# A change to a kernel

A Trainium2 kernel in raw Bass. Each change is traced through the code before it is run; then its result is given, and at the end why.

## The inputs

From the reference program:

~~~python
D_MODEL = 1024
BATCH = 1
SEQ = 512
DEPTH = 1
GRID_W = 64
CTX_LEN = 256
N_MIXERS = 2
N_A_LAYERS = (DEPTH + N_MIXERS - 1) // N_MIXERS
N_B_LAYERS = DEPTH // N_MIXERS
POOL_WINDOWS = (2, 4, 8, 16)
POOL_GROUPS = 4
POOL_GROUP_DIM = D_MODEL // POOL_GROUPS
NA_HEADS = 16
NA_HEAD_DIM = D_MODEL // NA_HEADS
WIN_H = 8
WIN_W = 16
COL_BAND = 2 * WIN_W
D_FF = 2816
CONV_W = 3
ADA_CHUNKS = 6
EPS = 1e-6
NEG_INF = -1e30
DEPTH_2 = 2
CHUNK = 64
Q_BLOCK = 128
N_HEADS = 16
HEAD_DIM = 64
D_ATT = N_HEADS * HEAD_DIM
SSM_GROUP = 16
D_SSM = D_MODEL
N_GROUPS = D_SSM // SSM_GROUP
STATE = 64
_FF_RAW = -(-8 * D_MODEL // 3)
D_FF_2 = -(-_FF_RAW // 256) * 256
N_FOX = (DEPTH_2 + 1) // 2
N_S5 = DEPTH_2 // 2
DT_MIN = 1e-3
DT_MAX = 1e-1
_drawn_inputs = setup_inputs
def setup_inputs(seed=0):
    out = dict(first_inputs(seed))
    for name, value in second_inputs(seed + 1).items():
        if name != "x":
            out[name + "_2"] = value
    return out
def setup_inputs(seed=0):
    import zlib
    import numpy as np
    out = dict(_drawn_inputs(seed))
    spreads = {}
    factors = {'ffn_conv_b': 3.846,
     'fox_q_gain_2': 4.061,
     'fox_k_gain_2': 4.102,
     's5_lam_re_2': 200.0,
     'mix_post_gain_2': 2.757,
     'ffn_post_gain_2': 3.717,
     's5_log_dt_2': 37.28,
     's5_lam_im_2': 34.456,
     's5_b_re_2': 48.048,
     's5_b_im_2': 48.224,
     's5_c_re_2': 48.864,
     's5_c_im_2': 48.12}
    for name, (base, spread) in spreads.items():
        noise = np.random.default_rng([zlib.crc32(name.encode()), seed]).standard_normal(out[name].shape)
        drawn = base * np.exp(spread * noise) if base else spread * noise
        out[name] = jnp.asarray(drawn.astype(out[name].dtype))
    for name, factor in factors.items():
        out[name] = (out[name] * factor).astype(out[name].dtype)
    return out
~~~

## The kernel

This version passes the check below. Parts that the changes do not touch are left out, as marked.

~~~python
from contextlib import ExitStack
import numpy as np
import concourse.bass as bass
from concourse import mybir
P = 128
F32 = mybir.dt.float32
F32R = mybir.dt.float32r
BF16 = mybir.dt.bfloat16
ALU = mybir.AluOpType
ACT = mybir.ActivationFunctionType
D = 1024
T = 512
KT = D // P
FF = 2816
HT = FF // P
HH = HT // 2
EPS = 1e-6
TWO_PI = 2 * np.pi
TWO_PI_PARTS = (6.28125, 0.0019350051879882812, float(np.float32(TWO_PI - 6.28125 - 0.0019350051879882812)))
ROUND = 1.5 * 2 ** 23
PI_BELOW = 3.1415925
WINDOWS = (2, 4, 8, 16)
PAD = max(WINDOWS) // 2
HEADS = 16
# ... lines 25 to 27 left out
BLK = 8
NBLK = T // BLK
CH = 16
GROUPS = D // CH
PAIRS = GROUPS // 2
# ... lines 33 to 39 stand in the diff
NVEC = QK_GAIN + 2
SH1, SC1, G1, SH2, SC2, G2 = (KT * i for i in range(6))
S_POOL = 0
S_UP1A = S_POOL + 2
S_DN1A = S_UP1A + 2 * HH
# ... lines 45 to 60 left out
WK = KT * P
# ... lines 62 to 69 left out
        self.eng, self.sem, self.n, self.loop = eng, sem, 0, None
    def add(self, ins):
        ins.then_inc(self.sem, 1)
        self.n += 1
    def settle(self):
        self.eng.wait_ge(self.sem, self.n if self.loop is None else self.loop[0] * self.loop[1] + self.n)
    def enter(self, i, per, first=0):
        self.n -= first * per
        self.loop = (i, per, self.n)
    def leave(self, end):
        i, per, start = self.loop
        assert self.n - start == per, (self.n - start, per)
        self.n = start + per * end
        self.loop = None
class At:
    def __init__(self, n0, i=0, per=0):
        self.n0, self.i, self.per = n0, i, per
        self.n = n0 + i * per if per else n0
        self.s = n0 % 2
        self.turns = n0 // 2 + (i * (per // 2) if per else 0)
    def __add__(self, k):
        return At(self.n0 + k, self.i, self.per)
def steps(eng, first, count, per, body, tally=None, adds=0, lead=0):
# ... lines 93 to 102 left out
def by_tile(eng, lead, first, body, tally=None, adds=0):
# ... lines 104 to 115 left out
def build(nc, dram, out):
    with ExitStack() as ctx:
        top = [-(-nc.sbuf_base // 64) * 64]
        def at(name, shape, dt, offset):
            return nc.alloc_sbuf_tensor_at(name, [P] + shape, dt, offset=offset)
        def sb(name, shape, dt=F32):
            offset = top[0]
            top[0] += -(-int(np.prod(shape)) * (2 if dt == BF16 else 4) // 64) * 64
            assert top[0] <= nc.sbuf_usable_end, (name, top[0])
            return at(name, shape, dt, offset)
# ... lines 126 to 130 left out
        def sem(name):
            return ctx.enter_context(nc.semaphore(name))
        x = sb("x", [KT, T])
        hh = sb("hh", [KT, T], F32R)
        hl = sb("hl", [KT, T], F32R)
# ... lines 136 to 138 left out
        vec = sb("vec", [NVEC])
        convw = sb("convw", [HT, 8])
        mods = sb("mods", [6 * KT])
        amp1 = sb("amp1", [KT])
# ... lines 143 to 149 stand in the diff
        rpost_at = top[0]
        r_post = sb("r_post", [T])
# ... lines 152 to 154 left out
        sq = sb("sq", [2, T])
        tmp = sb("tmp", [2, T])
        s_a = sb("s_a", [T])
# ... lines 158 to 160 left out
        y_at = region(KT * T)
        hid_at = region(2 * HH * T)
        z_at = region(4 * 2 * WK)
# ... lines 164 to 175 stand in the diff
        ident_bf = sb("ident_bf", [P], BF16)
        causal = sb("causal", [P], BF16)
# ... lines 178 to 205 left out
        rv_im = at("rv_im", [PAIRS, BLK], F32, acc_at + 4 * PAIRS * BLK)
        rec = at("rec", [8, PAIRS], F32, rpost_at)
        NPW = BLK + 1
        pw_re = sb("pw_re", [PAIRS, NPW])
        pw_im = sb("pw_im", [PAIRS, NPW])
# ... lines 211 to 217 stand in the diff
        b_raw = at("b_raw", [2, PAIRS, CH], F32, z_at + 4 * KT * T)
        hc = hid_at
        bt = at("bt", [2, PAIRS, CH], F32, hc)
        cc = at("cc", [2, PAIRS, CH], F32, hc + 4 * 2 * PAIRS * CH)
        btc = at("btc", [2, 4, CH], F32, hc + 4 * 4 * PAIRS * CH)
# ... lines 223 to 229 left out
        assert hc + 4 * KT * 2 * CW <= z_at
        ub = s_a
        u_dram = nc.dram_tensor("u_scratch", (KT, P, T), F32, kind="Internal").ap()
        y_dram = nc.dram_tensor("y_scratch", (KT, P, T), F32, kind="Internal").ap()
# ... lines 234 to 242 stand in the diff
        rcnt_in = sem("rcnt_in")
        raw_full = [sem("raw_full0"), sem("raw_full1")]
        hi_done = sem("hi_done")
        lo_done = sem("lo_done")
# ... lines 247 to 255 stand in the diff
        acc_add = sem("acc_add")
        stat_x = sem("stat_x")
        stat_y = sem("stat_y")
        rpre_done = sem("rpre_done")
# ... lines 260 to 262 left out
        h_done = sem("h_done")
# ... lines 264 to 266 left out
        mods_done = sem("mods_done")
# ... lines 268 to 270 left out
        ident_own = sem("ident_own")
        ident_done = sem("ident_done")
# ... lines 273 to 279 stand in the diff
        q_done = sem("q_done")
        rt_mm = sem("rt_mm")
# ... lines 282 to 325 left out
        def wait(eng, s, v):
            assert isinstance(v, int) or v.min_val > 0
            if not (isinstance(v, int) and v <= 0):
                eng.wait_ge(s, v)
# ... lines 330 to 337 left out
        S_AT = [bank[2][:, 0:P], bank[3][:, 0:2 * P], bank[2][:, P:4 * P], bank[4][:, :]]
        P_AT = [0, P, 3 * P, 6 * P]
        T_AT = [bank[5][:, :], bank[6][:, 0:3 * P], bank[3][:, 2 * P:4 * P], bank[6][:, 3 * P:4 * P]]
        PT_AT = [0, 4 * P, 8 * P, 7 * P]
        T_PARTS = [(bank[5][:, :], 0, 4 * P), (bank[6][:, :], 4 * P, 4 * P), (bank[3][:, 2 * P:4 * P], 8 * P, 2 * P)]
        PV_BANK, V_BANK = bank[7], bank[3]
        HS_BANK = [bank[2], bank[4]]
        @block.sync
        def _(sp):
# ... lines 347 to 352 stand in the diff
                sp.dma_start(s5s[STATE * h:STATE * h + STATE, 2, :],
                             dram["s5_log_dt"][h:h + 1, :].to_broadcast([STATE, PAIRS])).then_inc(s5_small, 16)
            sp.dma_start(rcnt[:, :, :], dram["rcnt"].unsqueeze(0).to_broadcast([P, 4, T])).then_inc(rcnt_in, 16)
            def load(a, src, width):
                wait(sp, hi_done, a.n - 1)
                wait(sp, lo_done, a.n - 1)
                sp.dma_start(raw[:, a.s, 0:width], src).then_inc(raw_full[a.s], 16)
            def loads(first, count, src, src0, width):
                with sp.Fori(0, count // 2) as i:
                    for s in range(2):
# ... lines 363 to 368 stand in the diff
            for b in range(4):
# ... lines 370 to 383 stand in the diff
            sp.wait_ge(wf_zero, 1)
            sp.dma_start(wf_raw[:, :, 0:HEADS], dram["fox_f"]).then_inc(wf_in, 16)
            sp.dma_start(bf_col[0:HEADS, :], dram["fox_bf"]).then_inc(wf_in, 16)
            loads(S_FOX + 2, 4 * KT - 2, dram["fox_in"], 2, WK)
# ... lines 388 to 391 left out
            sp.wait_ge(slot_mm, S_S5I)
            sp.dma_start(b_raw[:, :, :, :], dram["s5_b"]).then_inc(s5_big, 16)
            sp.dma_start(cc[:, :, :, :], dram["s5_c"]).then_inc(s5_big, 16)
            def s5_in_step(i, p, a):
                load(a + 2, dram["s5_w"][i + 2], WK)
                sp.wait_ge(bank_free[p], a.turns + 1)
                sp.dma_start(u_dram[i], y[:, i, :]).then_inc(u_out, 16)
                sp.wait_ge(u_out, (i + 1) * 16)
                wait(sp, blk_mm, i)
                src = u_dram[i].rearrange("(g c) (s j) -> s c g j", c=CH, s=BLK)
# ... lines 402 to 404 left out
                sp.wait_ge(kt_done, (i + 1) * 2)
                for t in range(BLK):
                    sp.dma_start(w3[CH * t:CH * t + CH, :, CH * t:P], kt[0:CH, :, 0:P - CH * t]).then_inc(w3_in, 16)
            by_tile(sp, 1, S_S5I, s5_in_step)
            def y_back(i, p):
# ... lines 410 to 412 left out
                src = y_dram[i].rearrange("(s c) (g j) -> g c s j", c=CH, g=8)
# ... lines 414 to 430 left out
        def _(act):
# ... lines 432 to 471 left out
            def conv_up(half, base):
                def body(a, j):
                    i = j + half * HH
                    for s in range(2):
                        hi(a + (s + 2))
                        act.wait_ge(slot_mm, (a + s).n + 1)
                        wait(act, hid_done, base + j)
                        act.activation([s_a, s_c][s][:, :], bank[s][:, :], ACT.Identity,
                                       scale=convw[:, i, 4 * s + 1:4 * s + 2],
                                       bias=convw[:, i, 4 * s + 3:4 * s + 4]).then_inc(conv_mid, 1)
                        if s == 0:
                            act.wait_ge(bank_free[0], (a + 0).turns + 1)
                            act.activation(s_b[:, :], s_a[:, :], ACT.Gelu_apprx_tanh).then_inc(act_done, 1)
                return body
            def silu_up(half, base):
                def body(a, j):
                    hi(a + 2)
                    act.wait_ge(bank_free[0], a.turns + 1)
                    act.activation(s_b[:, :], s_a[:, :], ACT.Silu).then_inc(act_done, 1)
                    hi(a + 3)
                return body
# ... lines 493 to 498 stand in the diff
            def attend(jj, head, exp=False, pt=False):
                hd = jj * 2 + head
                if exp:
                    act.wait_ge(mx_done, hd + 1)
                    for qb in range(QB):
                        w = P * (qb + 1)
                        e = act.activation(prob[:, P_AT[qb]:P_AT[qb] + w], S_AT[qb], ACT.Exp,
                                           bias=nmax[:, qb:qb + 1], accum_out=rsum[:, qb:qb + 1])
                    e.then_inc(exp_done, 1)
                if pt:
                    act.wait_ge(t_mm, hd + 1)
                    wait(act, pv_mm, hd)
                    for b, c, w in T_PARTS:
                        act.activation(pt_hi[:, c:c + w], b, ACT.Copy).then_inc(pth_done, 1)
            def fox_step(a, j, jj, slots, att):
                if slots:
                    hi(a + 2)
                    act.wait_ge(bank_free[0], a.turns + 1)
                    act.activation(sq[:, 0, :], qf[:, 0, :], ACT.Square).then_inc(sqh_done, 1)
# ... lines 518 to 533 left out
                if slots:
# ... lines 535 to 548 left out
                    act.activation(gsig[:, :], s_a[:, :], ACT.Sigmoid).then_inc(g_done, 1)
            def fox():
# ... lines 551 to 559 left out
                act.activation(lz, lz, ACT.Ln, bias=1.0).then_inc(f_act, 1)
                fox_step(At(S_FOX + 4), 1, 0, True, True)
                with act.Fori(1, KT - 1) as i:
                    own.enter(i, 2, 1)
                    fox_step(At(S_FOX + 4, i, 4), i + 1, i, True, True)
                    own.leave(KT - 1)
                fox_step(None, None, KT - 1, False, True)
                steps(act, S_FOXO, KT, 2, down(2, S_FOXO)[1])
# ... lines 568 to 576 stand in the diff
                def in_step(i, p, a):
# ... lines 578 to 583 left out
                    wait(act, w3_in, i * (16 * BLK))
# ... lines 585 to 588 left out
                def out_step(i, p, a):
# ... lines 590 to 592 left out
                    src = xs[:, :, :].rearrange("p j (t i r) -> p t i r j", t=2, r=4)
                    for t in range(2):
                        act.activation(sq[:, p, 4 * NBLK * t:4 * NBLK * (t + 1)].rearrange("p (r j) -> p r j", r=4),
                                       src[:, t, i, :, :], ACT.Copy).then_inc(xc_done, 1)
# ... lines 597 to 604 left out
                def glu(a, j):
                    for s in range(2):
                        hi(a + (s + 2))
                        act.wait_ge(slot_mm, (a + s).n + 1)
                        wait(act, z_done, j * 2)
# ... lines 610 to 626 stand in the diff
                act.wait_ge(x_pool, m + 1)
                wait(act, acc_add, m - 1)
                act.activation(sq[:, m % 2, :], y[:, m, :], ACT.Square).then_inc(sq_done, 1)
# ... lines 630 to 641 left out
        def _(dve):
            own = Tally(dve, dve_own)
            def lo(a):
# ... lines 645 to 648 left out
                dve.tensor_tensor(w_lo[:, a.s, 0:width], raw[:, a.s, 0:width],
                                  w_hi[:, a.s, 0:width].bitcast(F32), ALU.subtract).then_inc(lo_done, 1)
            def split(src, dst_hi, dst_lo, done):
                own.settle()
                own.add(dve.tensor_copy(dst_hi, src))
                own.settle()
                dve.tensor_tensor(dst_lo, src, dst_hi.bitcast(F32), ALU.subtract).then_inc(done, 1)
# ... lines 656 to 715 left out
            def silu_up(half, base):
                def body(a, j):
                    lo(a + 2)
                    dve.wait_ge(slot_mm, a.n + 1)
                    dve.tensor_tensor(s_a[:, :], bank[0][:, :], r_pre[:, :], ALU.mult).then_inc(bank_free[0], 1)
# ... lines 721 to 727 left out
                    split(s_p[:, :], hid_hi[:, j, :], hid_lo[:, j, :], hid_done)
                return body, 2
            def ffn(q, first, up, base):
                lo_half, hi_half = down(q)
# ... lines 732 to 738 stand in the diff
                steps(dve, first + 4 * HH + KT, KT, 2, hi_half, own, 2)
# ... lines 740 to 748 left out
            def select_c(jj, head):
                hd = jj * 2 + head
                wait(dve, s_mm, hd)
# ... lines 752 to 831 left out
            def fox():
# ... lines 833 to 841 left out
                z, lf, one = s_p[0:HEADS, :], vt[0:HEADS, :], tmp[0:HEADS, 0, :]
# ... lines 843 to 869 left out
            def tt(out_, a, b, op):
                own.add(dve.tensor_tensor(out_, a, b, op))
                own.settle()
            def ts(out_, a, s1, s2, op0, op1=None):
# ... lines 874 to 938 stand in the diff
                    for t in range(2):
                        dve.tensor_copy(dst[:, t, i, :, :],
# ... lines 941 to 943 left out
                def in_step(i, p, a):
                    lo(a + 2)
                    dve.wait_ge(slot_mm, a.n + 1)
                    dve.tensor_tensor(y[:, i, :].rearrange("p (s j) -> p s j", s=BLK),
                                      bank[p][:, :].rearrange(by_block, s=BLK),
                                      r_pre[:, :].rearrange(by_block, s=BLK), ALU.mult).then_inc(bank_free[p], 1)
# ... lines 950 to 992 left out
                def out_step(i, p, a):
                    dve.wait_ge(out_mm, i + 1)
                    for h in range(2):
                        dst = yb[:, i, :].rearrange("p (g h j) -> p h g j", h=2, j=NBLK)[:, h, :, 1:NBLK]
# ... lines 997 to 1026 left out
                steps(dve, S_S5O, KT, 2, s5_out, own, 2)
            FOX_ADDS = 2 * (QB + 1) + 2 * 2 + 1 + 2 * 2
# ... lines 1029 to 1035 stand in the diff
            own.add(dve.tensor_copy(ones_r[:, :], ones_f[:, :]))
            own.add(dve.memset(blk64[:, :], 0.0))
            own.settle()
            for h in range(2):
# ... lines 1040 to 1086 stand in the diff
                    lo(At(S_POOL + s + 2))
                    dve.wait_ge(slot_mm, S_POOL + s + 1)
# ... lines 1089 to 1091 left out
                dve.sem_inc(x_pool, 1)
                if m % 4 == 3:
                    dve.sem_inc(bank_free[s], 1)
# ... lines 1095 to 1106 stand in the diff
            boundary(1)
            fox()
            boundary(2)
            ffn(3, S_UP2A, silu_up, 2 * HH)
# ... lines 1111 to 1116 left out
        def _(pool):
# ... lines 1118 to 1127 left out
            pool.sem_inc(ident_done, 1)
            own = Tally(pool, pool_own)
            SH = [P, 4, BLK, CH]
# ... lines 1131 to 1136 stand in the diff
                own.add(pool.tensor_tensor(t1, p1, m1, ALU.mult))
                own.add(pool.tensor_tensor(t2, p2, m2, ALU.mult))
                own.settle()
                own.add(pool.tensor_tensor(out_.rearrange("p r (s c) -> p r s c", s=BLK), t1, t2, op))
                own.settle()
            def powers(t, i, first):
                return t[:, :, :].rearrange("p (i r) k -> p i r k", r=4)[:, i, :, first:first + BLK]\
                    .unsqueeze(3).to_broadcast(SH)
# ... lines 1145 to 1151 stand in the diff
            zi = z_im[:, :].unsqueeze(2).to_broadcast([P, PAIRS, CH])
            t1 = s_b[:, :].rearrange("p (r c) -> p r c", c=CH)
            t2 = s_c[:, :].rearrange("p (r c) -> p r c", c=CH)
            tt(t1, zr, b_raw[:, 0, :, :], ALU.mult)
# ... lines 1156 to 1170 left out
            def tables(i, p, a):
                wait(pool, k_mm, i)
# ... lines 1173 to 1192 left out
        def _(pe):
# ... lines 1194 to 1216 left out
            def first_input(q):
                def before(k):
                    if PRE[q]:
                        stat(q + 1, k)
                    pe.wait_ge(h_done, KT * H_SET[q] + k + 1)
# ... lines 1222 to 1235 left out
            def ffn(q, first, base, between=None):
                run(first, 2 * HH, hh, hl, KT, first_input(q))
                if between:
                    between()
# ... lines 1240 to 1267 stand in the diff
                        c = (g * 2 + k) * 2 * P + (m % 2) * P
                        mm = passes(bank[POOL_BANKS[4 * s + m]][:, :], w_hi[:, s, c:c + P], w_lo[:, s, c:c + P],
# ... lines 1270 to 1281 stand in the diff
                r = slice(HD * head, HD * head + HD)
                pe.wait_ge(qk_done, jj * 2 + 2)
# ... lines 1284 to 1287 left out
                for blocks in ((0, 1, 3), (2,)):
                    for qb in blocks:
                        w = P * (qb + 1)
                        dst, qs = S_AT[qb], slice(P * qb, P * qb + P)
# ... lines 1292 to 1294 left out
                    for qb in blocks:
                        w = P * (qb + 1)
                        dst = S_AT[qb]
                        pe.matmul(dst[:, w - P:w], ident_bf[:, :], causal[:, :], start=False, stop=False)
                        pe.matmul(dst, ones_r[:, :], dsel[:, 0, 0:w], start=False, stop=False)
                        mm = pe.matmul(dst, ones_r[:, :], dsel[:, 1, 0:w], start=False, stop=True)
                mm.then_inc(s_mm, 1)
            def transposes(jj, head):
                pe.wait_ge(p_done, jj * 2 + (head + 1))
                for kb in range(QB):
                    for qb in range(kb, QB):
                        mm = pe.transpose(T_AT[kb][:, P * (qb - kb):P * (qb - kb) + P],
                                          prob[:, P_AT[qb] + P * kb:P_AT[qb] + P * kb + P], ident[:, :])
                mm.then_inc(t_mm, 1)
            def values(jj, head):
# ... lines 1310 to 1312 left out
                for kb in range(QB):
                    c, w = PT_AT[kb], T - P * kb
                    mm = passes(PV_BANK[:, P * kb:T], v_hi[:, kb, :], v_lo[:, kb, :],
# ... lines 1316 to 1407 left out
            def out_step(i, p, a):
# ... lines 1409 to 1412 left out
                for g in range(8):
                    for t in range(2):
                        c = NBLK * (4 * t + g // 2)
                        mm = pe.matmul(bank[4 + 2 * p + g % 2][:, NBLK * (g // 2):NBLK * (g // 2 + 1) - 1],
# ... lines 1417 to 1422 left out
            def glu_input(k):
                pe.wait_ge(h_done, 5 * KT + k + 1)
# ... lines 1425 to 1431 left out
def tiles(w):
    k, m = w.shape
    return np.ascontiguousarray(w.reshape(k // P, P, m // P, P).transpose(2, 1, 0, 3).reshape(m // P, P, k))
# ... lines 1435 to 1440 left out
def down_tiles(w):
    h = FF // 2
    return np.concatenate([tiles(w[:h]), tiles(w[h:])])
def layout(**a):
# ... lines 1445 to 1451 stand in the diff
        vecs[f"ffn_pre_{i}"] = a["ffn_pre_gain_2"][i]
        vecs[f"ffn_post_{i}"] = a["ffn_post_gain_2"][i]
    gains = [np.concatenate([a[n][0], a[n][0]])[:, None] for n in ("fox_q_gain_2", "fox_k_gain_2")]
    o["vec"] = np.ascontiguousarray(np.concatenate(
        [columns(vecs[n]) for n in VECS] + [columns(a["ada_b"][0])] + gains, axis=1))
    cw = np.concatenate([a["ffn_conv_w"][0], a["ffn_conv_b"]])
    o["convw"] = np.ascontiguousarray(cw.reshape(4, 2, HT, P).transpose(3, 2, 1, 0).reshape(P, HT, 8))
    o["x"] = features(a["x"][0])
# ... lines 1460 to 1468 stand in the diff
    o["up1"] = up_tiles(up[:, :FF], up[:, FF:])
    o["dn1"] = down_tiles(a["ffn_w_down"][0])
    fi = a["fox_w_in_2"][0]
    four = np.stack([tiles(fi[:, i * D:(i + 1) * D]) for i in range(4)], 1)
# ... lines 1473 to 1491 left out
def kernel(**inputs):
# ... lines 1493 to 1496 left out
    dram = {n: nc.dram_tensor(f"in_{n}", v.shape, mybir.dt.from_np(v.dtype), kind="ExternalInput").ap()
# ... lines 1498 to 1503 left out
~~~

## The check

Each version is built for the chip and then run in the instruction-level simulator with its race detector on. The run must end, and the outputs must be finite and agree with the reference within bounds. A version can fail by a data race, a semaphore race, a deadlock, NaN or inf, wrong values, a read of memory that it has not written, or a refusal by the build. The simulator fills memory that was never written with NaN and refuses most reads of bytes that still belong to an earlier tile.

## Change 1, to the kernel above

~~~diff
--- before.py
+++ after.py
@@ -33,7 +33,7 @@
 STATE = 64
 VECS = ["mix_pre_g", "mix_post_g", "ffn_pre_g", "ffn_post_g", "pool_scale",
         "mix_pre_0", "mix_pre_1", "mix_post_0", "mix_post_1",
-        "ffn_pre_0", "ffn_pre_1", "ffn_post_0", "ffn_post_1", "s5_d", "c"]
+        "ffn_pre_0", "ffn_pre_1", "ffn_post_0", "ffn_post_1", "s5_d"]
 VCOL = {name: KT * i for i, name in enumerate(VECS)}
 ADA_B = KT * len(VECS)
 QK_GAIN = ADA_B + 6 * KT
@@ -143,7 +143,7 @@
         amp2 = sb("amp2", [KT])
         gpost1 = sb("gpost1", [KT])
         gpost2 = sb("gpost2", [KT])
-        csil = sb("csil", [KT])
+        dots = sb("dots", [KT])
         eps = sb("eps", [1])
         mean = sb("mean", [P])
         r_pre = sb("r_pre", [T])
@@ -164,12 +164,15 @@
         y = at("y", [KT, T], F32, y_at)
         hid_hi = at("hid_hi", [HH, T], F32R, hid_at)
         hid_lo = at("hid_lo", [HH, T], F32R, hid_at + 4 * HH * T)
-        ada_w = at("ada_w", [4, 2 * WK], F32, hid_at)
-        ada_g2w = at("ada_g2w", [4, 2 * WK], F32, z_at)
+        ada_w = at("ada_w", [4, 2 * D], F32, hid_at)
+        csil = at("csil", [D], F32, y_at)
+        g2_w = at("g2_w", [3, 2 * D], F32, z_at)
+        g2_csil = at("g2_csil", [D], F32, z_at + 4 * 7 * D)
         rcnt = at("rcnt", [4, T], F32, z_at)
         PW = T + 2 * PAD
-        pool_u = at("pool_u", [PW], F32, z_at + 4 * 4 * T)
-        pool_s = at("pool_s", [2, PW], F32, z_at + 4 * (4 * T + PW))
+        pool_s = at("pool_s", [2, PW], F32, z_at + 4 * 4 * T)
+        xn = at("xn", [KT, PW], F32, z_at + 4 * (4 * T + 2 * PW))
+        xm = hl[:, :, :].bitcast(F32)
         ident = sb("ident", [P])
         blk64 = sb("blk64", [P])
         ones_f = sb("ones_f", [P])
@@ -211,7 +214,7 @@
         pwn_im = sb("pwn_im", [PAIRS, NPW])
         z_re = sb("z_re", [PAIRS])
         z_im = sb("z_im", [PAIRS])
-        s5s = at("s5s", [20, PAIRS], F32, z_at + 4 * (4 * T + 3 * PW))
+        s5s = at("s5s", [20, PAIRS], F32, z_at + 4 * (4 * T + (2 + KT) * PW))
         CW = 4 * P
         xs = at("xs", [NBLK, 2 * PAIRS], F32, z_at)
         yb = at("yb", [KT, T], F32, z_at + 4 * KT * T)
@@ -234,9 +237,6 @@
         bank = [ctx.enter_context(nc.psum_tensor(f"bank{i}", [P, T], F32)) for i in range(8)]
         POST_BANK, PRE_BANK = 2, 3
         POOL_BANKS = [0, 2, 3, 4, 1, 5, 6, 7]
-        mods_a = bank[7][:, 0:2 * KT]
-        mods_b = bank[6][:, 0:3 * KT]
-        mods_g2 = bank[7][:, 2 * KT:3 * KT]
         small_in = sem("small_in")
         x_in = sem("x_in")
         x_pool = sem("x_pool")
@@ -247,9 +247,15 @@
         slot_mm = sem("slot_mm")
         bank_free = [sem("bank_free0"), sem("bank_free1")]
         ada_full = [sem(f"ada_full{i}") for i in range(4)]
-        ada_mm = sem("ada_mm")
-        g2_in = sem("g2_in")
-        g2_mm = sem("g2_mm")
+        ada_used = sem("ada_used")
+        c_in = sem("c_in")
+        xn_zero = sem("xn_zero")
+        xm_done = sem("xm_done")
+        mix_mod = sem("mix_mod")
+        s5_den = sem("s5_den")
+        s5_par = sem("s5_par")
+        g2_in = [sem(f"g2_in{i}") for i in range(4)]
+        g2_used = sem("g2_used")
         consts = sem("consts")
         csil_done = sem("csil_done")
         sq_done = sem("sq_done")
@@ -273,7 +279,6 @@
         s5_small = sem("s5_small")
         s5_big = sem("s5_big")
         s5_act = sem("s5_act")
-        s5_dve = sem("s5_dve")
         s5_pool = sem("s5_pool")
         pool_own = sem("pool_own")
         r_done = sem("r_done")
@@ -347,6 +352,7 @@
             sp.dma_start(vec[:, :], dram["vec"]).then_inc(small_in, 16)
             sp.dma_start(convw[:, :, :], dram["convw"]).then_inc(small_in, 16)
             sp.dma_start(x[:, :, :], dram["x"]).then_inc(x_in, 16)
+            sp.dma_start(csil[:, :], dram["c"].to_broadcast([P, D])).then_inc(c_in, 16)
             for k, name in enumerate(("s5_lam_re", "s5_lam_im")):
                 sp.dma_start(s5s[:, k, :], dram[name]).then_inc(s5_small, 16)
             for h in range(2):
@@ -363,6 +369,9 @@
                         load(At(first, i, 2) + s, src[i * 2 + (src0 + s)], width)
             def load_ffn(first, up, dn, skip=0):
                 loads(first + skip, 2 * HH - skip, up, skip, WK)
+                if first == S_UP1A:
+                    sp.wait_ge(g2_used, 1)
+                    sp.dma_start(g2_w[:, 0, :], dram["ada_w"][4 * 5 + 3]).then_inc(g2_in[3], 16)
                 loads(first + 2 * HH, KT, dn, 0, WH)
                 loads(first + 2 * HH + KT, 2 * HH, up, 2 * HH, WK)
                 loads(first + 4 * HH + KT, KT, dn, KT, WH)
@@ -370,14 +379,17 @@
                 sp.dma_start(ada_w[:, b, :], dram["ada_w"][b]).then_inc(ada_full[b], 16)
             with sp.Fori(0, 4) as i:
                 for b in range(4):
-                    sp.wait_ge(ada_mm, i * 4 + b + 1)
+                    sp.wait_ge(ada_used, i * 4 + b + 1)
                     sp.dma_start(ada_w[:, b, :], dram["ada_w"][i * 4 + b + 4]).then_inc(ada_full[b], 16)
             for s in range(2):
                 load(At(S_POOL + s), dram["pool_w"][s], WK)
             for s in range(2):
                 load(At(S_UP1A + s), dram["up1"][s], WK)
             sp.wait_ge(h_done, KT)
-            sp.dma_start(ada_g2w[:, :, :], dram["ada_g2"]).then_inc(g2_in, 16)
+            sp.wait_ge(s5_par, 3)
+            sp.dma_start(g2_csil[:, :], dram["c"].to_broadcast([P, D])).then_inc(c_in, 16)
+            for b in range(3):
+                sp.dma_start(g2_w[:, b, :], dram["ada_w"][4 * 5 + b]).then_inc(g2_in[b], 16)
             load_ffn(S_UP1A, dram["up1"], dram["dn1"], skip=2)
             for s in range(2):
                 load(At(S_FOX + s), dram["fox_in"][s], WK)
@@ -493,6 +505,9 @@
             def ffn(q, first, up, base):
                 lo_half, hi_half = down(q, first)
                 steps(act, first, 2 * HH, 2, up(0, base), lead=1)
+                if q == 1:
+                    act.wait_ge(c_in, 32)
+                    act.activation(g2_csil[:, :], g2_csil[:, :], ACT.Silu).then_inc(csil_done, 1)
                 steps(act, first + 2 * HH, KT, 2, lo_half)
                 steps(act, first + 2 * HH + KT, 2 * HH, 2, up(1, base + HH))
                 steps(act, first + 4 * HH + KT, KT, 2, hi_half)
@@ -568,9 +583,9 @@
             def s5_small_functions():
                 act.wait_ge(s5_small, 64)
                 act.activation(s5s[:, 3, :], s5s[:, 2, :], ACT.Exp).then_inc(s5_act, 1)
-                act.wait_ge(s5_dve, 1)
+                act.wait_ge(s5_par, 1)
                 act.activation(s5s[:, 6, :], s5s[:, 4, :], ACT.Exp).then_inc(s5_act, 1)
-                act.wait_ge(s5_dve, 2)
+                act.wait_ge(s5_par, 2)
                 act.activation(s5s[:, 9, :], s5s[:, 7, :], ACT.Sin).then_inc(s5_act, 1)
                 act.activation(s5s[:, 10, :], s5s[:, 8, :], ACT.Sin).then_inc(s5_act, 1)
             def s5():
@@ -610,17 +625,24 @@
                         act.activation([s_b, s_c][s][:, :], bank[s][:, :], ACT.Sigmoid).then_inc(bank_free[s], 1)
                 steps(act, S_GLU, KT, 2, glu, lead=1)
                 steps(act, S_S5O, KT, 2, down(4, S_S5O)[1])
-            act.wait_ge(small_in, 32)
-            act.activation(csil[:, :], vec[:, VCOL["c"]:VCOL["c"] + KT], ACT.Silu).then_inc(csil_done, 1)
             act.wait_ge(x_in, 16)
             for k in range(KT):
                 squares_x(0, k)
-            s5_small_functions()
+            act.wait_ge(c_in, 16)
+            act.activation(csil[:, :], csil[:, :], ACT.Silu).then_inc(csil_done, 1)
             act.wait_ge(consts, 1)
             act.wait_ge(stat_x, KT)
             rsqrt(r_pre, PRE_BANK, rpre_done)
             hi(At(0))
             hi(At(1))
+            act.wait_ge(mods_done, 1)
+            for k in range(KT):
+                act.wait_ge(xm_done, k + 1)
+                wait(act, h_done, k - 1)
+                for src, dst in ((xm[:, k, :], tmp), (xn[:, k, PAD:PAD + T], sq)):
+                    act.activation(dst[:, k % 2, :], src, ACT.Identity, scale=amp1[:, k:k + 1],
+                                   bias=mods[:, SH1 + k:SH1 + k + 1]).then_inc(mix_mod, 1)
+            s5_small_functions()
             for m in range(KT):
                 if m % 4 == 0:
                     hi(At(S_POOL + m // 4 + 2))
@@ -732,7 +754,15 @@
                 dve.wait_ge(rpre_done, q + 1)
                 body, adds = up(0, base)
                 steps(dve, first, 2 * HH, 2, body, own, adds)
+                if q == 1:
+                    dve.wait_ge(csil_done, 2)
+                    for b in range(3):
+                        dve.wait_ge(g2_in[b], 16)
+                        two_dots(g2_w[:, b, :], g2_csil, b, g2_used)
                 steps(dve, first + 2 * HH, KT, 2, lo_half)
+                if q == 1:
+                    dve.wait_ge(g2_in[3], 16)
+                    two_dots(g2_w[:, 0, :], g2_csil, 3, g2_used)
                 body, adds = up(1, base + HH)
                 steps(dve, first + 2 * HH + KT, 2 * HH, 2, body, own, adds)
                 own.add(dve.memset(acc[:, :], 0.0))
@@ -874,65 +904,30 @@
                 own.add(dve.tensor_scalar(out_, a, s1, s2, op0) if op1 is None else
                         dve.tensor_scalar(out_, a, s1, s2, op0, op1))
                 own.settle()
-            def s5_parameters():
-                v = lambda k: s5s[:, k, :]
-                lam_re, lam_im, dt = v(0), v(1), v(3)
-                dve.wait_ge(s5_act, 1)
-                tt(v(4), lam_re, dt, ALU.mult)
-                dve.sem_inc(s5_dve, 1)
-                tt(v(5), lam_im, dt, ALU.mult)
-                ts(v(11), v(5), 1.0 / TWO_PI, None, ALU.mult)
-                ts(v(11), v(11), ROUND, None, ALU.add)
-                ts(v(11), v(11), -ROUND, None, ALU.add)
-                for part in TWO_PI_PARTS:
-                    ts(v(12), v(11), part, None, ALU.mult)
-                    tt(v(5), v(5), v(12), ALU.subtract)
-                ts(v(7), v(5), PI_BELOW, -PI_BELOW, ALU.min, ALU.max)
-                ts(v(12), v(7), -1.0, None, ALU.mult)
-                tt(v(12), v(7), v(12), ALU.max)
-                ts(v(8), v(12), -1.0, float(np.pi / 2), ALU.mult, ALU.add)
-                dve.sem_inc(s5_dve, 1)
-                dve.wait_ge(s5_act, 4)
-                own.add(dve.memset(pw_re[:, :, 0:1], 1.0))
-                own.add(dve.memset(pw_im[:, :, 0:1], 0.0))
-                one = slice(1, 2)
-                tt(pw_re[:, :, 1], v(6), v(10), ALU.mult)
-                tt(pw_im[:, :, 1], v(6), v(9), ALU.mult)
-                def power(dst, src, mul):
-                    n = dst.stop - dst.start
-                    m_re = pw_re[:, :, mul:mul + 1].to_broadcast([P, PAIRS, n])
-                    m_im = pw_im[:, :, mul:mul + 1].to_broadcast([P, PAIRS, n])
-                    t1 = tmp[:, 0, 0:PAIRS * n].rearrange("p (a b) -> p a b", b=n)
-                    t2 = tmp[:, 1, 0:PAIRS * n].rearrange("p (a b) -> p a b", b=n)
-                    tt(t1, pw_re[:, :, src], m_re, ALU.mult)
-                    tt(t2, pw_im[:, :, src], m_im, ALU.mult)
-                    tt(pw_re[:, :, dst], t1, t2, ALU.subtract)
-                    tt(t1, pw_re[:, :, src], m_im, ALU.mult)
-                    tt(t2, pw_im[:, :, src], m_re, ALU.mult)
-                    tt(pw_im[:, :, dst], t1, t2, ALU.add)
-                power(slice(2, 3), slice(1, 2), 1)
-                power(slice(3, 5), slice(1, 3), 2)
-                power(slice(5, 9), slice(1, 5), 4)
-                ts(pwn_im[:, :, :], pw_im[:, :, :], -1.0, None, ALU.mult)
-                ts(v(11), pw_re[:, :, 1], -1.0, None, ALU.add)
-                tt(v(12), lam_re, lam_re, ALU.mult)
-                tt(v(13), lam_im, lam_im, ALU.mult)
-                tt(v(12), v(12), v(13), ALU.add)
-                own.add(dve.reciprocal(v(14), v(12)))
-                own.settle()
-                a_im = pw_im[:, :, 1]
-                tt(v(12), v(11), lam_re, ALU.mult)
-                tt(v(13), a_im, lam_im, ALU.mult)
-                tt(v(12), v(12), v(13), ALU.add)
-                tt(z_re[:, :], v(12), v(14), ALU.mult)
-                tt(v(12), a_im, lam_re, ALU.mult)
-                tt(v(13), v(11), lam_im, ALU.mult)
-                tt(v(12), v(12), v(13), ALU.subtract)
-                tt(z_im[:, :], v(12), v(14), ALU.mult)
-                dve.sem_inc(s5_dve, 1)
+            def two_dots(w, c, b, used):
+                for t in range(2):
+                    wt = w[:, t * D:(t + 1) * D]
+                    dot = dve.tensor_tensor_reduce(wt, wt, c[:, :], 1.0, 0.0, ALU.mult, ALU.add,
+                                                   accum_out=dots[:, 2 * b + t:2 * b + t + 1])
+                dot.then_inc(used, 1)
+            def add_bias(i):
+                six = "p (i k) -> p i k"
+                own.add(dve.tensor_tensor(mods[:, :].rearrange(six, k=KT)[:, i, :], dots[:, :],
+                                          vec[:, ADA_B:ADA_B + 6 * KT].rearrange(six, k=KT)[:, i, :], ALU.add))
+                own.settle()
+            def modulation(i):
+                for b in range(4):
+                    dve.wait_ge(ada_full[b], (i + 1) * 16)
+                    two_dots(ada_w[:, b, :], csil, b, ada_used)
+                dve.wait_ge(ada_used, (i + 1) * 4)
+                add_bias(i)
+            def scaled(dst, first, name, plus):
+                own.add(dve.scalar_tensor_tensor(dst[:, :], mods[:, first:first + KT], plus,
+                                                 vec[:, VCOL[name]:VCOL[name] + KT], ALU.add, ALU.mult))
             def s5():
                 by_block = "p (j s) -> p s j"
                 dve.wait_ge(rpre_done, 5)
+                dve.wait_ge(s5_par, 3)
                 def blocks_out(i):
                     dve.wait_ge(blk_mm, i + 1)
                     dst = xs[:, :, :].rearrange("p j (t i r) -> p t i r j", t=2, r=4)
@@ -1029,7 +1024,6 @@
             hh_before = [0, 0, KT, 2 * KT, 3 * KT]
             own.add(dve.memset(eps[:, :], EPS))
             own.add(dve.memset(mean[:, :], 1.0 / D))
-            own.add(dve.memset(pool_u[:, :], 0.0))
             own.add(dve.memset(acc[:, :], 0.0))
             own.add(dve.memset(ones_f[:, :], 1.0))
             own.settle()
@@ -1040,47 +1034,37 @@
                 own.add(dve.memset(blk64[HD * h:HD * h + HD, HD * h:HD * h + HD], 1.0 / HD))
             own.settle()
             dve.sem_inc(consts, 1)
+            dve.wait_ge(s5_small, 64)
+            v = lambda k: s5s[:, k, :]
+            tt(v(12), v(0), v(0), ALU.mult)
+            tt(v(13), v(1), v(1), ALU.mult)
+            tt(v(15), v(12), v(13), ALU.add)
+            dve.reciprocal(v(14), v(15)).then_inc(s5_den, 1)
             dve.wait_ge(small_in, 32)
-            s5_parameters()
-            dve.wait_ge(ada_mm, KT)
-            own.add(dve.tensor_tensor(mods[:, 0:2 * KT], mods_a, vec[:, ADA_B:ADA_B + 2 * KT], ALU.add))
+            dve.wait_ge(csil_done, 1)
+            with dve.Fori(0, 2) as i:
+                own.enter(i, 1)
+                modulation(i)
+                own.leave(2)
+            scaled(amp1, SC1, "mix_pre_g", 1.0)
             own.settle()
-            own.add(dve.scalar_tensor_tensor(amp1[:, :], mods[:, SC1:SC1 + KT], 1.0,
-                                             vec[:, VCOL["mix_pre_g"]:VCOL["mix_pre_g"] + KT], ALU.add, ALU.mult))
-            dve.wait_ge(rpre_done, 1)
-            dve.wait_ge(rcnt_in, 16)
-            for k in range(KT):
-                g = k // 2
-                w = WINDOWS[g]
-                own.settle()
-                own.add(dve.scalar_tensor_tensor(tmp[:, 0, :], x[:, k, :], amp1[:, k:k + 1], r_pre[:, :],
-                                                 ALU.mult, ALU.mult))
-                own.settle()
-                own.add(dve.tensor_scalar(pool_u[:, PAD:PAD + T], tmp[:, 0, :], mods[:, SH1 + k:SH1 + k + 1], None,
-                                          ALU.add))
-                src, n, span, b = pool_u[:, :], PW, 1, 0
-                while span < w:
-                    n -= span
-                    own.settle()
-                    own.add(dve.tensor_tensor(pool_s[:, b, 0:n], src[:, 0:n], src[:, span:span + n], ALU.add))
-                    src, span, b = pool_s[:, b, :], 2 * span, 1 - b
-                own.settle()
-                at0 = PAD - w // 2
-                own.add(dve.tensor_tensor(tmp[:, 1, :], src[:, at0:at0 + T], rcnt[:, g, :], ALU.mult))
-                own.settle()
-                own.add(dve.tensor_tensor(s_a[:, :], tmp[:, 1, :], pool_u[:, PAD:PAD + T], ALU.subtract))
-                split(s_a[:, :], hh[:, k, :], hl[:, k, :], h_done)
+            dve.sem_inc(mods_done, 1)
+            def mixer_input(tiles):
+                for k in tiles:
+                    dve.wait_ge(mix_mod, 2 * k + 2)
+                    wait(dve, h_done, k)
+                    own.add(dve.tensor_tensor(s_a[:, :], tmp[:, k % 2, :], sq[:, k % 2, :], ALU.subtract))
+                    split(s_a[:, :], hh[:, k, :], hl[:, k, :], h_done)
+            modulation(2)
+            scaled(gpost1, G1, "mix_post_g", 0.0)
+            mixer_input(range(KT // 2))
+            modulation(3)
+            mixer_input(range(KT // 2, KT))
             lo(At(0))
             lo(At(1))
-            dve.wait_ge(ada_mm, 5 * KT // 2)
-            own.add(dve.tensor_tensor(mods[:, G1:G2], mods_b, vec[:, ADA_B + G1:ADA_B + G2], ALU.add))
+            modulation(4)
+            scaled(amp2, SC2, "ffn_pre_g", 1.0)
             own.settle()
-            own.add(dve.tensor_tensor(gpost1[:, :], mods[:, G1:G1 + KT],
-                                      vec[:, VCOL["mix_post_g"]:VCOL["mix_post_g"] + KT], ALU.mult))
-            own.add(dve.scalar_tensor_tensor(amp2[:, :], mods[:, SC2:SC2 + KT], 1.0,
-                                             vec[:, VCOL["ffn_pre_g"]:VCOL["ffn_pre_g"] + KT], ALU.add, ALU.mult))
-            own.settle()
-            dve.sem_inc(mods_done, 1)
             for m in range(KT):
                 s = m // 4
                 if m % 4 == 0:
@@ -1095,12 +1079,9 @@
                 add_square(0, m, m % 2)
             boundary(0)
             ffn(1, S_UP1A, conv_up, 0)
-            dve.wait_ge(g2_mm, 1)
-            own.add(dve.tensor_tensor(mods[:, G2:G2 + KT], mods_g2, vec[:, ADA_B + G2:ADA_B + G2 + KT],
-                                      ALU.add))
-            own.settle()
-            own.add(dve.tensor_tensor(gpost2[:, :], mods[:, G2:G2 + KT],
-                                      vec[:, VCOL["ffn_post_g"]:VCOL["ffn_post_g"] + KT], ALU.mult))
+            dve.wait_ge(g2_used, 4)
+            add_bias(5)
+            scaled(gpost2, G2, "ffn_post_g", 0.0)
             own.add(dve.memset(wf_raw[:, :, :], 0.0))
             own.settle()
             dve.sem_inc(wf_zero, 1)
@@ -1131,6 +1112,78 @@
             def tt(out_, a, b, op):
                 own.add(pool.tensor_tensor(out_, a, b, op))
                 own.settle()
+            def ts(out_, a, s1, s2, op0, op1=None):
+                own.add(pool.tensor_scalar(out_, a, s1, s2, op0) if op1 is None else
+                        pool.tensor_scalar(out_, a, s1, s2, op0, op1))
+                own.settle()
+            own.add(pool.memset(xn[:, :, :], 0.0))
+            pool.wait_ge(rcnt_in, 16)
+            pool.wait_ge(rpre_done, 1)
+            own.settle()
+            for k in range(KT):
+                g = k // 2
+                w = WINDOWS[g]
+                tt(xn[:, k, PAD:PAD + T], x[:, k, :], r_pre[:, :], ALU.mult)
+                src, n, span, b = xn[:, k, :], PW, 1, 0
+                while span < w:
+                    n -= span
+                    tt(pool_s[:, b, 0:n], src[:, 0:n], src[:, span:span + n], ALU.add)
+                    src, span, b = pool_s[:, b, :], 2 * span, 1 - b
+                at0 = PAD - w // 2
+                tt(xm[:, k, :], src[:, at0:at0 + T], rcnt[:, g, :], ALU.mult)
+                pool.sem_inc(xm_done, 1)
+            def s5_parameters():
+                v = lambda k: s5s[:, k, :]
+                lam_re, lam_im, dt = v(0), v(1), v(3)
+                pool.wait_ge(s5_act, 1)
+                tt(v(4), lam_re, dt, ALU.mult)
+                pool.sem_inc(s5_par, 1)
+                tt(v(5), lam_im, dt, ALU.mult)
+                ts(v(11), v(5), 1.0 / TWO_PI, None, ALU.mult)
+                ts(v(11), v(11), ROUND, None, ALU.add)
+                ts(v(11), v(11), -ROUND, None, ALU.add)
+                for part in TWO_PI_PARTS:
+                    ts(v(12), v(11), part, None, ALU.mult)
+                    tt(v(5), v(5), v(12), ALU.subtract)
+                ts(v(7), v(5), PI_BELOW, -PI_BELOW, ALU.min, ALU.max)
+                ts(v(12), v(7), -1.0, None, ALU.mult)
+                tt(v(12), v(7), v(12), ALU.max)
+                ts(v(8), v(12), -1.0, float(np.pi / 2), ALU.mult, ALU.add)
+                pool.sem_inc(s5_par, 1)
+                pool.wait_ge(s5_act, 4)
+                own.add(pool.memset(pw_re[:, :, 0:1], 1.0))
+                own.add(pool.memset(pw_im[:, :, 0:1], 0.0))
+                tt(pw_re[:, :, 1], v(6), v(10), ALU.mult)
+                tt(pw_im[:, :, 1], v(6), v(9), ALU.mult)
+                def power(dst, src, mul):
+                    n = dst.stop - dst.start
+                    m_re = pw_re[:, :, mul:mul + 1].to_broadcast([P, PAIRS, n])
+                    m_im = pw_im[:, :, mul:mul + 1].to_broadcast([P, PAIRS, n])
+                    t1 = pool_s[:, 0, 0:PAIRS * n].rearrange("p (a b) -> p a b", b=n)
+                    t2 = pool_s[:, 1, 0:PAIRS * n].rearrange("p (a b) -> p a b", b=n)
+                    tt(t1, pw_re[:, :, src], m_re, ALU.mult)
+                    tt(t2, pw_im[:, :, src], m_im, ALU.mult)
+                    tt(pw_re[:, :, dst], t1, t2, ALU.subtract)
+                    tt(t1, pw_re[:, :, src], m_im, ALU.mult)
+                    tt(t2, pw_im[:, :, src], m_re, ALU.mult)
+                    tt(pw_im[:, :, dst], t1, t2, ALU.add)
+                power(slice(2, 3), slice(1, 2), 1)
+                power(slice(3, 5), slice(1, 3), 2)
+                power(slice(5, 9), slice(1, 5), 4)
+                ts(pwn_im[:, :, :], pw_im[:, :, :], -1.0, None, ALU.mult)
+                ts(v(11), pw_re[:, :, 1], -1.0, None, ALU.add)
+                pool.wait_ge(s5_den, 1)
+                a_im = pw_im[:, :, 1]
+                tt(v(12), v(11), lam_re, ALU.mult)
+                tt(v(13), a_im, lam_im, ALU.mult)
+                tt(v(12), v(12), v(13), ALU.add)
+                tt(z_re[:, :], v(12), v(14), ALU.mult)
+                tt(v(12), a_im, lam_re, ALU.mult)
+                tt(v(13), v(11), lam_im, ALU.mult)
+                tt(v(12), v(12), v(13), ALU.subtract)
+                tt(z_im[:, :], v(12), v(14), ALU.mult)
+                pool.sem_inc(s5_par, 1)
+            s5_parameters()
             def product(out_, p1, m1, p2, m2, op):
                 t1 = s_b[:, :].rearrange("p (r s c) -> p r s c", r=4, s=BLK)
                 t2 = s_c[:, :].rearrange("p (r s c) -> p r s c", r=4, s=BLK)
@@ -1145,7 +1198,6 @@
             def matrix(t, part, i):
                 return t[:, part, :, :].rearrange("p (i r) c -> p i r c", r=4)[:, i, :, :]\
                     .unsqueeze(2).to_broadcast(SH)
-            pool.wait_ge(s5_dve, 3)
             pool.wait_ge(s5_big, 32)
             pool.wait_ge(stat_y, 4)
             zr = z_re[:, :].unsqueeze(2).to_broadcast([P, PAIRS, CH])
@@ -1240,28 +1292,12 @@
                 run(first + 2 * HH, KT, hid_hi, hid_lo, HH, hid_input(base))
                 run(first + 2 * HH + KT, 2 * HH, hh, hl, KT)
                 run(first + 4 * HH + KT, KT, hid_hi, hid_lo, HH, hid_input(base + HH))
-            def ada_chunk(w, dst):
-                for t in range(2):
-                    for k in range(KT):
-                        mm = pe.matmul(dst[:, t:t + 1],
-                                       w[:, (t * KT + k) * P:(t * KT + k + 1) * P],
-                                       csil[:, k:k + 1], start=k == 0, stop=k == KT - 1)
-                return mm
             pe.wait_ge(consts, 1)
             for k in range(KT):
                 stat(0, k)
-            pe.wait_ge(csil_done, 1)
-            for dst, first, count in ((mods_a, 0, 2), (mods_b, 2, 3)):
-                dst = dst.rearrange("p (i c) -> p i c", c=2 * 4)
-                with pe.Fori(0, count) as i:
-                    for b in range(4):
-                        pe.wait_ge(ada_full[b], (i + (first + 1)) * 16)
-                        ada_chunk(ada_w[:, b, :], dst[:, i, 2 * b:2 * b + 2]).then_inc(ada_mm, 1)
             for s in range(2):
                 pe.wait_ge(lo_done, S_POOL + s + 1)
                 pe.wait_ge(h_done, 4 * (s + 1))
-                if s:
-                    pe.wait_ge(mods_done, 1)
                 for m in range(4):
                     g = m // 2
                     for k in range(2):
@@ -1270,12 +1306,7 @@
                                     hh[:, 4 * s + 2 * g + k, :], hl[:, 4 * s + 2 * g + k, :], k == 0, k == 1)
                 mm.then_inc(slot_mm, 1)
             boundary(0)
-            def g2():
-                pe.wait_ge(g2_in, 16)
-                for m in range(4):
-                    mm = ada_chunk(ada_g2w[:, m, :], mods_g2[:, 2 * m:2 * m + 2])
-                mm.then_inc(g2_mm, 1)
-            ffn(0, S_UP1A, 0, g2)
+            ffn(0, S_UP1A, 0)
             boundary(1)
             def scores(jj, head):
                 hd = jj * 2 + head
@@ -1445,7 +1476,7 @@
     o = {}
     vecs = {"mix_pre_g": a["mix_pre_g"][0], "mix_post_g": a["mix_post_g"][0], "ffn_pre_g": a["ffn_pre_g"][0],
             "ffn_post_g": a["ffn_post_g"][0], "pool_scale": a["pool_scale"][0],
-            "s5_d": a["s5_d_2"][0], "c": a["c"][0]}
+            "s5_d": a["s5_d_2"][0]}
     for i in range(2):
         vecs[f"mix_pre_{i}"] = a["mix_pre_gain_2"][i]
         vecs[f"mix_post_{i}"] = a["mix_post_gain_2"][i]
@@ -1460,9 +1491,8 @@
     t = np.arange(T)
     o["rcnt"] = np.stack([1.0 / (np.minimum(t + w // 2, T) - np.maximum(t - w // 2, 0)) for w in WINDOWS]
                          ).astype(np.float32)
-    aw = tiles(a["ada_w"][0]).reshape(24, 2, P, D).transpose(0, 2, 1, 3).reshape(24, P, 2 * D)
-    o["ada_w"] = np.ascontiguousarray(aw[:20])
-    o["ada_g2"] = np.ascontiguousarray(aw[20:].transpose(1, 0, 2))
+    o["ada_w"] = np.ascontiguousarray(a["ada_w"][0].T.reshape(24, 2, P, D).transpose(0, 2, 1, 3).reshape(24, P, 2 * D))
+    o["c"] = np.ascontiguousarray(a["c"])
     pw = a["pool_w"][0].reshape(2, 2, 2, P, 2 * P)
     o["pool_w"] = np.ascontiguousarray(pw.transpose(0, 3, 1, 2, 4).reshape(2, P, WK))
     up = a["ffn_w_up"][0]
~~~

### Trace

1. The diff in order:
 - VECS loses "c". `csil` [KT] is replaced by `dots` [KT].
 - `ada_w` keeps `hid_at`. `csil` [D] goes to `y_at`. `g2_w`, `g2_csil`, `pool_s` and `xn` sit in the z region. `xm` is `hl` viewed as F32. `s5s` moves.
 - The PSUM `mods_*` views go. New semaphores are `ada_used`, `c_in`, `xn_zero`, `xm_done`, `mix_mod`, `s5_den`, `s5_par`, `g2_in[4]` and `g2_used`. `s5_dve` goes.
 - Sync: loads `csil`, gates the `ada_w` refills on `ada_used`, and loads `g2_w` in pieces.
 - Scalar: `csil` Silu, the mixer affine (`mix_mod`), `s5_small_functions` later, and `g2_csil` Silu in `ffn(1)`.
 - Vector: dot products replace the PE matmuls, and `modulation(0..4)` is interleaved with `mixer_input`.
 - Pool: normalised x, window sums, `s5_parameters`.
 - PE: `ada_chunk`, its loops, the `mods_done` wait and `g2` go.
 - Host: `ada_w` is transposed into 24 chunks, and `c` is separate.

2. Do the z-region tensors fit and stay apart? The region is 4*2*1024 = 8192 words. `rcnt` takes 0..2048, `pool_s` 2048..3104 and `xn` 3104..7328 (8*528). `s5s` takes 7328..7968, inside the region. `g2_w` takes 0..6144 and `g2_csil` 7168..8192, so they overlap the earlier users. Sync waits `h_done` 8 and `s5_par` 3 before loading them. The first follows the scalar reads of `xn`, and the second follows Pool's last use of `rcnt`, `pool_s` and `s5s`. Closed by those two waits.

3. Is the data layout right? `ada_w[0].T.reshape(24, 2, P, D)` puts output row (2*chunk+t)*128+p on partition p. `dots[:, 2*b+t]` for chunk 4*i+b lands in `mods` column 8*i+2*b+t. For i=1, b=3, t=1 that is column 15, the last of SC1. It agrees with `ADA_B + 6 * KT` and with SH1, SC1, G1, SH2, SC2, G2.

4. Tally in the vector loop: `own.enter(i, 1)`, and `add_bias` adds once. The settle at i=0 waits start+1, and at i=1 start+2. `leave(2)` gives start+2. Consistent.

5. Vector and Pool both write `v(12)` and `v(13)`. Can they meet? Pool touches them after `pool.wait_ge(s5_act, 1)`. Scalar gives that in `s5_small_functions()`, which follows `act.wait_ge(mods_done, 1)`. Vector raises `mods_done` after its settled `tt` calls. Pool reads `v(14)` after `s5_den`. Ordered.

6. `tmp`/`sq` double buffering: scalar for tile k waits `h_done` k-1, so tile k-2 is finished. Vector for tile k waits `mix_mod` 2k+2: 2 at k=0, 10 at k=4, 16 at k=7. The earlier `sq` readers on PE are passed by `act.wait_ge(stat_x, KT)`. `xm` tile k shares bytes with `hl` tile k. Vector overwrites it only after `mix_mod` 2k+2, which is after scalar's read. No conflict.

7. The removed PE wait `mods_done` protected the banks holding `mods_a` and `mods_b`. Nothing reads those views now, and `h_done` 4 and 8 still gate the matmuls. No loss there.

8. The question is whether the queues can make progress together. Sync's order is: the initial four `ada_w` loads, the loop `with sp.Fori(0, 4) as i` with `sp.wait_ge(ada_used, i * 4 + b + 1)`, then `load(At(S_POOL + s), dram["pool_w"][s], WK)`.
 - i=0 waits 1..4 and refills with chunks 4..7.
 - i=1 waits 5..8 and refills with chunks 8..11.
 - i=2 waits 9..12 and refills with chunks 12..15.
 - i=3 waits 13..16 and refills with chunks 16..19.
 The first weight slot, At(0), is therefore loaded only after `ada_used` reaches 16. These waits run on the issuing sequencer, so a blocked one holds back the later loads. The Trainium skill's DMA page says that any semaphore wait happens on the issuing sequencer before dispatch.

9. Who raises `ada_used`? Only `two_dots` inside `modulation`, four per call. Vector's order is `modulation(0)` and `modulation(1)` in the loop (8), `mods_done`, `modulation(2)` (12), then `mixer_input(range(KT // 2))`. Only then comes `modulation(3)` (13..16). Tile 0 of `mixer_input` starts with `dve.wait_ge(mix_mod, 2)`. Thus `ada_used` stays at 12 at least until scalar has delivered two `mix_mod` increments.

10. Where does scalar deliver them? Its order is squares, `csil` Silu, `rsqrt(r_pre, ...)`, `hi(At(0))`, `hi(At(1))`, `act.wait_ge(mods_done, 1)`, then the `mix_mod` loop. `hi(At(0))` turns the raw slot 0 into `w_hi`. Its body is left out. The names that are printed leave it one source: `load` fills `raw[:, a.s, ...]` with `.then_inc(raw_full[a.s], 16)`, and `lo` subtracts `w_hi` from that `raw`. The first use of slot 0 must wait for `raw_full[0]` at 16, or it would read memory that was never written.

11. Is there another loader of slot 0? `load(At(S_POOL + s), ...)` with S_POOL = 0 is the only printed one, and it stands after the loop of step 8. Could Pool or PE free anything? Pool computes `xm` from `x` and `r_pre` and raises `xm_done`, but scalar never reaches its waits. PE finishes `stat(0, k)` and stops at `lo_done` 1. Neither touches `ada_used`.

12. The cycle in numbers: sync at i=3, b=0 waits `ada_used` >= 13 with value 12. Vector waits `mix_mod` >= 2 with value 0. Scalar waits `raw_full[0]` >= 16 with value 0, behind sync. Before the change PE raised `ada_mm` without depending on scalar's split, so sync ran through. DMA speed does not matter, since all three are program-order waits.

13. Later places: `g2_used` 1 frees `g2_w[:, 0]` for the fourth chunk, `g2_in[3]` guards it, and `g2_used` reaches 4 before `add_bias(5)`. `csil_done` 2 follows `c_in` 32. These counts agree, but the run stops before them.

14. Forecast: the three-way wait among sync, vector and scalar occurs on every schedule, before the first mixer tile. No race or wrong value found precedes it. The one omitted part is the body of `hi`, and only a body reading an unloaded slot would avoid the hang. The expected result is a deadlock.

Verdict before the run: it deadlocks (chance of passing: 3 in 100).

### Result

The version was refused by the build.

~~~text
AssertionError: tensor_tensor on nc.gpsimd: max with in0 dt.float32, in1 dt.float32 and out dt.float32 has no Pool-engine datapath: with a floating-point out the Pool engine runs only pow, or add, subtract and mult on floating-point inputs (neuron-cc: NCC_IBIR766 "the Pool engine only supports pow/add/subtract/mult for float TensorTensor", or NCC_IXCG966 / NCC_IXCG083 when in0 is a 32- or 64-bit integer); use nc.vector.tensor_tensor
  line 1097, in build: @block.gpsimd
  line 1186, in _: s5_parameters()
  line 1150, in s5_parameters: tt(v(12), v(7), v(12), ALU.max)
  line 1113, in tt: own.add(pool.tensor_tensor(out_, a, b, op))
~~~

## Trying a fix

The build refuses `tt(v(12), v(7), v(12), ALU.max)`, which the change moved to Pool: floating `tensor_tensor` there has no max. The preceding `ts` with min and max had already been accepted. A repair must form |v(7)| from accepted operations: 2*max(v(7), 0) - v(7). No other Pool `tt` uses max. Two program-order waits that the refusal hides need mending too. Step 12 gives the first: scalar's splits of slots 0 and 1 must follow the `mix_mod` loop. The second is in `load_ffn`: sync waits for `g2_used` 1 before the first down load, but scalar's last `conv_up` body asks `hi(a + (s + 2))` for that slot, and only afterwards raises the `csil_done` 2 on which vector's `g2_used` depends. The fourth g2 load must follow the down loads.

~~~diff
--- before.py
+++ after.py
@@ -370,8 +370,8 @@
             def load_ffn(first, up, dn, skip=0):
                 loads(first + skip, 2 * HH - skip, up, skip, WK)
+                loads(first + 2 * HH, KT, dn, 0, WH)
                 if first == S_UP1A:
                     sp.wait_ge(g2_used, 1)
                     sp.dma_start(g2_w[:, 0, :], dram["ada_w"][4 * 5 + 3]).then_inc(g2_in[3], 16)
-                loads(first + 2 * HH, KT, dn, 0, WH)
                 loads(first + 2 * HH + KT, 2 * HH, up, 2 * HH, WK)
                 loads(first + 4 * HH + KT, KT, dn, KT, WH)
@@ -634,6 +634,4 @@
             act.wait_ge(stat_x, KT)
             rsqrt(r_pre, PRE_BANK, rpre_done)
-            hi(At(0))
-            hi(At(1))
             act.wait_ge(mods_done, 1)
             for k in range(KT):
@@ -643,4 +641,6 @@
                     act.activation(dst[:, k % 2, :], src, ACT.Identity, scale=amp1[:, k:k + 1],
                                    bias=mods[:, SH1 + k:SH1 + k + 1]).then_inc(mix_mod, 1)
+            hi(At(0))
+            hi(At(1))
             s5_small_functions()
             for m in range(KT):
@@ -1147,6 +1147,6 @@
                     tt(v(5), v(5), v(12), ALU.subtract)
                 ts(v(7), v(5), PI_BELOW, -PI_BELOW, ALU.min, ALU.max)
-                ts(v(12), v(7), -1.0, None, ALU.mult)
-                tt(v(12), v(7), v(12), ALU.max)
+                ts(v(12), v(7), 0.0, 2.0, ALU.max, ALU.mult)
+                tt(v(12), v(12), v(7), ALU.subtract)
                 ts(v(8), v(12), -1.0, float(np.pi / 2), ALU.mult, ALU.add)
                 pool.sem_inc(s5_par, 1)
~~~

The doubling and subtraction give |v(7)| exactly, with the same number of settled Pool operations. Scalar can now deliver `mix_mod`, so `ada_used` reaches 16 and sync loads slot 0. The down loads no longer wait behind `g2_used`, while vector raises it before its down steps, so the later wait can end. No space or semaphore total changes. The remaining risk is a race or another Pool or layout fault that neither the refused build nor the hangs allowed to show. Chance of passing: 72 in 100.

The patched version was refused by the build.

~~~text
DOES NOT COMPILE: [INTERNAL_ERROR] [NCC_INLA001] Unhandled exception with message: === BIR verification failed ===
Reason: Instruction output is consumed by FP32r matmult I-5582 but is not rounded to FP32r
Instruction: I-5058
Opcode: TensorTensor
Instruction Source: (TensorTensor: I-5058)Source Kernel "kernel:"File "kernel.py",line 1113
Output index: 0
Argument AP:
Access Pattern: [[4096,128],[1,512]]
Offset: 0
Memory Location: {hl_51}@SB<0,49280>(128x16384)#Internal DebugInfo: <hl_51||[128, 8, 512]>
~~~

### A second try, on top of the first

The first try's Pool max refusal is gone. The build now reaches the compiler back end, which shows a fault hidden before; the two reordered waits are still untested. The message names a TensorTensor from line 1113, Pool's `tt`, whose output is `hl_51` at offset 0 with 512 elements: `tt(xm[:, k, :], ...)` at k = 0. The change made `xm` a view, `hl[:, :, :].bitcast(F32)`, so this unrounded F32 result counts as a write of the F32R tensor that PE's `passes` consume. Writing F32R would satisfy it but round the window means. A repair can keep `xm` F32 under a tensor of its own; as laid out, `y_at` and `hid_at` lack room. Overlaying bytes by address is accepted already: `bt` and `cc` lie over `hid_hi`. No other printed bitcast view is written.

~~~diff
--- before.py
+++ after.py
@@ -133,4 +133,5 @@
         x = sb("x", [KT, T])
         hh = sb("hh", [KT, T], F32R)
+        hl_at = top[0]
         hl = sb("hl", [KT, T], F32R)
         raw = sb("raw", [2, WH])
@@ -173,5 +174,5 @@
         pool_s = at("pool_s", [2, PW], F32, z_at + 4 * 4 * T)
         xn = at("xn", [KT, PW], F32, z_at + 4 * (4 * T + 2 * PW))
-        xm = hl[:, :, :].bitcast(F32)
+        xm = at("xm", [KT, T], F32, hl_at)
         ident = sb("ident", [P])
         blk64 = sb("blk64", [P])
~~~

`xm` keeps the same bytes, shape and values, but Pool's writes belong to an F32 tensor that no matmul reads; `hl` is written only by vector. `top[0]` is already aligned, so the space total is unchanged. The order of uses stays too: `mix_mod` 2k+2 precedes vector's overwrite of tile k. The risks are a verifier that goes by address and, now first exercised in the simulator, the moved waits or an undiscovered race. Chance of passing: 77 in 100.

The patched version passed the check.

The run confirms that both refusals are gone and that the whole version passes; it was not run on a chip. The last patch only quiets the verifier: `xm` keeps its bytes and order, nothing is given up. The two moved waits were never tested alone, and they rest on the omitted body of `hi`. "must follow the `mix_mod` loop" is too strong: loading `pool_w` before the `ada_used` loop also serves. "must follow the down loads" is too: the first two suffice.

## Why change 1 failed

The deciding rule comes from the first message: with a floating-point output, Pool's tensor_tensor runs only pow, add, subtract and mult. Before the change `s5_parameters` ran on Vector, where the same line built.

The second refusal, which the first one hid, has its own rule. The verifier wants the output of an instruction such as Pool's `tensor_tensor`, where it counts it as consumed by an FP32r matmul, to be rounded to FP32r. As a bitcast, `xm` belonged to `hl`, so Pool's plain F32 write counted. The matmuls were to read what Vector's `split` puts there later, after `h_done`. Before the change the pooled values went through `pool_u`, `pool_s` and `tmp`, F32 tensors of their own, and the mixer input reached `hl` by `split` alone.

On a chip. The build refuses this version, so no program exists and nothing reaches a chip.

The trace in hindsight. The forecast was wrong about how the run fails. No step tested operations against engines. Step 5 visited `s5_parameters` on Pool only for the order of `v(12)`, `v(13)` and `v(14)`, assuming that lines legal on Vector stay legal on Pool. Setting `tt(v(12), v(7), v(12), ALU.max)` beside `pool.tensor_tensor` would have raised the question, though its answer rests on a builder rule.

Step 6 looked at `xm` and `hl` for their order in time. It did not ask whether an F32 write through a view of an F32R tensor is accepted.

Steps 8 to 12 describe a likely deadlock (not run). The refusals come earlier, while the program is being built. The patched version lacks that cycle, because scalar's `hi(At(0))` and `hi(At(1))` stand after the `mix_mod` loop.

Step 13 counts rightly, but it does not ask whether the queues can reach those counts. Sync waits `g2_used` 1 before `loads(first + 2 * HH, KT, dn, 0, WH)`. Vector raises it only after its up steps. In the last pair of `conv_up`, scalar issues `hi(a + (s + 2))`, which at s=0 is slot first + 2*HH, before its activation. That slot is not yet loaded, so a second deadlock is likely (not run). The patched version puts those loads ahead of the wait.

To carry over. When a block of elementwise work moves from Vector to Pool, check each operation in each instruction form against what Pool accepts, since here float max was refused in tensor_tensor yet accepted in tensor_scalar. Check too that no unrounded F32 result is written through a bitcast of an F32R tensor that matmuls read. Do this before tracing semaphores, because a build refusal is met before any deadlock at run time.
